# A change to a kernel

A Trainium2 kernel in raw Bass. Each change is traced through the code before it is run; then its result is given, and at the end why.

## The inputs

From the reference program:

~~~python
D_MODEL = 1024
BATCH = 1
SEQ = 512
DEPTH = 2
CONV_WIDTH = 3
A_WIDTH = D_MODEL // 2
A_HEADS = 8
B_WIDTH = D_MODEL // 2
POOL_WINDOWS = (2, 4, 8, 16)
N_POOL_GROUPS = len(POOL_WINDOWS)
POOL_GROUP = B_WIDTH // N_POOL_GROUPS
EVEN_IN = 3 * A_WIDTH + B_WIDTH
HEAD_DIM = 64
N_HEADS = D_MODEL // HEAD_DIM
DILATED_PAIRS = ((128, 1), (512, 4), (2048, 16))
N_REL_BUCKETS = 32
REL_MAX_DISTANCE = 2048
D_FF = 2816
EPS = 1e-6
MASK_VALUE = -1e30
N_EVEN = (DEPTH + 1) // 2
N_ODD = DEPTH // 2
kernel_name = "hybrid_conv_pool_dilated_attn_trunk"
_drawn_inputs = setup_inputs
def setup_inputs(seed: int = 0) -> dict:
    key = jax.random.key(seed)
    ks = jax.random.split(key, 20)
    f32 = jnp.float32
    def nrm(k, shape, scale):
        return jax.random.normal(k, shape, f32) * scale
    return {
        "x": nrm(ks[0], (BATCH, SEQ, D_MODEL), 1.0),
        "rel_bias": nrm(ks[1], (N_REL_BUCKETS, N_HEADS), 0.5),
        "even_norm": 1.0 + nrm(ks[2], (N_EVEN, D_MODEL), 0.02),
        "even_w_in": nrm(ks[3], (N_EVEN, D_MODEL, EVEN_IN), D_MODEL ** -0.5),
        "even_conv_w": nrm(ks[4], (N_EVEN, CONV_WIDTH, A_WIDTH), CONV_WIDTH ** -0.5),
        "even_pool_w": nrm(ks[5], (N_EVEN, N_POOL_GROUPS, POOL_GROUP, POOL_GROUP), POOL_GROUP ** -0.5),
        "even_pool_scale": 1.0 + nrm(ks[6], (N_EVEN, B_WIDTH), 0.02),
        "even_w_out": nrm(ks[7], (N_EVEN, D_MODEL, D_MODEL), D_MODEL ** -0.5),
        "odd_norm": 1.0 + nrm(ks[8], (N_ODD, D_MODEL), 0.02),
        "odd_w_qkv": nrm(ks[9], (N_ODD, D_MODEL, 3 * D_MODEL), D_MODEL ** -0.5),
        "odd_q_norm": 1.0 + nrm(ks[10], (N_ODD, HEAD_DIM), 0.02),
        "odd_k_norm": 1.0 + nrm(ks[11], (N_ODD, HEAD_DIM), 0.02),
        "odd_w_o": nrm(ks[12], (N_ODD, D_MODEL, D_MODEL), D_MODEL ** -0.5),
        "ffn_norm": 1.0 + nrm(ks[13], (DEPTH, D_MODEL), 0.02),
        "ffn_w_up": nrm(ks[14], (DEPTH, D_MODEL, 2 * D_FF), D_MODEL ** -0.5),
        "ffn_conv_w": nrm(ks[15], (DEPTH, CONV_WIDTH, 2 * D_FF), CONV_WIDTH ** -0.5),
        "ffn_conv_b": nrm(ks[16], (DEPTH, 2 * D_FF), 0.02),
        "ffn_w_down": nrm(ks[17], (DEPTH, D_FF, D_MODEL), D_FF ** -0.5),
    }
def setup_inputs(seed=0):
    import zlib
    import numpy as np
    out = dict(_drawn_inputs(seed))
    spreads = {}
    factors = {'even_pool_scale': 5.192,
     'odd_norm': 8.0,
     'odd_q_norm': 8.0,
     'odd_k_norm': 8.0,
     'ffn_norm': 3.309,
     'ffn_conv_b': 3.44}
    for name, (base, spread) in spreads.items():
        noise = np.random.default_rng([zlib.crc32(name.encode()), seed]).standard_normal(out[name].shape)
        drawn = base * np.exp(spread * noise) if base else spread * noise
        out[name] = __import__('jax').numpy.asarray(drawn.astype(out[name].dtype))
    for name, factor in factors.items():
        out[name] = (out[name] * factor).astype(out[name].dtype)
    return out
~~~

## The kernel

This version passes the check below. Parts that the changes do not touch are left out, as marked.

~~~python
from contextlib import ExitStack
import math
import numpy as np
import concourse.bass as bass
from concourse import mybir
F32 = mybir.dt.float32
F32R = mybir.dt.float32r
I32 = mybir.dt.int32
ALU = mybir.AluOpType
ACT = mybir.ActivationFunctionType
P = 128
SEQ = 512
D = 1024
KT = D // P
TB = SEQ // P
D_FF = 2816
FT = D_FF // P
A_WIDTH = D // 2
GROUPS = A_WIDTH // P
POOL_WINDOWS = (2, 4, 8, 16)
PAD = max(POOL_WINDOWS)
TAPS = 3
HEAD = 64
PAIRS = D // (2 * HEAD)
DILATED = ((128, 1), (512, 4), (2048, 16))
BUCKETS = 32
REL_MAX = 2048
EPS = 1e-6
MASKED = -1e30
NVEC = SEQ + 2 * P
RING = 4
SLOT = KT * P
DOWN_SPLIT = (6, 6, 5, 5)
assert sum(DOWN_SPLIT) == FT
U_IN = 0
U_OUT = U_IN + 4 * GROUPS
U_UP0 = U_OUT + KT
U_DOWN0 = U_UP0 + 2 * FT
U_QKV = U_DOWN0 + 4 * KT
U_WO = U_QKV + 4 * PAIRS
U_UP1 = U_WO + KT
U_DOWN1 = U_UP1 + 2 * FT
UNITS = U_DOWN1 + 4 * KT
assert all(u % RING == 0 for u in (U_OUT, U_UP0, U_DOWN0, U_QKV, U_WO, U_UP1, U_DOWN1, UNITS))
C_GAIN = 0
C_QK = C_GAIN + 4 * KT
C_CONVA = C_QK + 2
C_PSCALE = C_CONVA + TAPS * GROUPS
C_FFN = C_PSCALE + GROUPS
C_ONE = C_FFN + 2 * FT * 8
C_HEAD = C_ONE + 1
C_INV = C_HEAD + 2
C_IDENT = C_INV + GROUPS * PAD
NPAR = C_IDENT + P
MIX = 0
POOLED = 8
POOLW = 12
QT = 8
KTILE = 12
KREST = 8
VT = 10
PT = 16
VW = 4 * HEAD
SCORES = sum(P * (b + 1) for b in range(TB))
PACK = [(3, 0, 512), (2, 512, 384), (0, 896, 128), (1, 1024, 256)]
MAGIC = float(0x5F3759DF)
WARM = 3
def relative_bucket(dist):
    exact = BUCKETS // 2
    if dist < exact:
        return dist
    large = exact + int(math.log(dist / exact) / math.log(REL_MAX / exact) * (BUCKETS - exact))
    return min(large, BUCKETS - 1)
def shape_constants():
    onehot = np.zeros((BUCKETS, NVEC), np.float32)
    count = np.full((2 * PAIRS, NVEC), MASKED, np.float32)
    for y in range(P - 1, P - 1 + SEQ):
        dist = y - (P - 1)
        n = sum(dist % dil == 0 and dist <= window for window, dil in DILATED)
        if n:
            onehot[relative_bucket(dist), y] = 1.0
            count[:, y] = math.log(n)
    return onehot, count
class Steps:
    def __init__(self, eng, sem):
        self.eng, self.sem, self.base, self.n = eng, sem, 0, 0
    def link(self, instruction):
        self.n += 1
        instruction.then_inc(self.sem, 1)
        self.eng.wait_ge(self.sem, self.base + self.n)
    def loop(self, i, first, per):
        self.before = self.base + self.n
        self.base, self.n, self.per = self.before + (i - first) * per, 0, per
    def end(self, rounds):
        assert self.n == self.per, (self.n, self.per)
        self.base, self.n = self.before + rounds * self.per, 0
def trunk(nc, xt, params, onehot, count, rel, poolw, w_in, w_out, w_up, w_down, w_qkv, w_o, out):
    bias_rows = nc.dram_tensor("bias_rows", [2 * PAIRS, NVEC], F32, kind="Internal").ap()
    with ExitStack() as ctx:
        def sb(name, shape, dt=F32):
            return ctx.enter_context(nc.sbuf_tensor(name, shape, dt))
        def sem(name):
            return ctx.enter_context(nc.semaphore(name))
        x = sb("x", [P, KT, SEQ])
        xh = sb("xh", [P, KT, SEQ], F32R)
        xl = sb("xl", [P, KT, SEQ], F32R)
        bh = sb("bh", [P, FT, SEQ], F32R)
        bl = sb("bl", [P, FT, SEQ], F32R)
        raw = [sb(f"raw{s}", [P, SLOT]) for s in range(RING)]
        wh = [sb(f"wh{s}", [P, SLOT], F32R) for s in range(RING)]
        wl = [sb(f"wl{s}", [P, SLOT], F32R) for s in range(RING)]
# ... lines 112 to 115 left out
        acc = sb("acc", [P, SEQ])
# ... lines 117 to 122 left out
        def tiles(sizes):
            at, views = 0, []
            for n in sizes:
                views.append(work[:, at:at + n])
                at += n
            assert at <= 6200
            return views
# ... lines 130 to 138 left out
        sq_first = [sq[:], pooled, cs, pin[:, 0:SEQ]]
# ... lines 140 to 144 left out
        bank = [ctx.enter_context(nc.psum_tensor(f"bank{b}", [P, SEQ], F32)) for b in range(4)]
        spt = ctx.enter_context(nc.psum_tensor("spt", [P, 3 * SEQ], F32))
        obank = ctx.enter_context(nc.psum_tensor("obank", [P, SEQ], F32))
        rbank = [spt[:, 0:SEQ], spt[:, SEQ:2 * SEQ]]
        nbank = spt[:, 2 * SEQ:3 * SEQ]
        mbank = bank[3]
        s_par = sem("s_par")
        s_par_b = sem("s_par_b")
        s_warm = sem("s_warm")
        s_xin = [sem(f"s_xin{n}") for n in range(4)]
        s_pool = sem("s_pool")
        s_setup = sem("s_setup")
        s_bvmm = sem("s_bvmm")
        s_bv = sem("s_bv")
        s_rows = sem("s_rows")
        s_raw = [sem(f"s_raw{s}") for s in range(RING)]
        s_raw_a = sem("s_raw_a")
        s_hi_a = sem("s_hi_a")
        s_lo_a = sem("s_lo_a")
        s_hi = sem("s_hi")
        s_lo = sem("s_lo")
        s_unit = sem("s_unit")
        s_x = sem("s_x")
        s_xh = sem("s_xh")
        s_xl = sem("s_xl")
# ... lines 170 to 224 left out
        s_store = sem("s_store")
        def col(c):
            return par[:, bass.ds(c, 1)] if not isinstance(c, int) else par[:, c:c + 1]
        def tile(buf, k):
            if isinstance(k, int):
                return buf[:, k, :]
            return buf[:, bass.ds(k, 1), :].rearrange("p a t -> p (a t)")
        def plain(ap):
            return ap.bitcast(F32)
        ident = par[:, C_IDENT:C_IDENT + P]
        def half(h):
            return slice(h * HEAD, (h + 1) * HEAD)
        def spread(view, dims):
            return bass.AP(tensor=view.tensor, offset=view.offset, ap=[view.ap[0]] + dims)
        bhf = bh[:, :, :].rearrange("p a t -> p (a t)")
        blf = bl[:, :, :].rearrange("p a t -> p (a t)")
        def v_tile(parity):
            at = VT * SEQ + parity * TB * VW
            return blf[:, at:at + TB * VW]
        def v_heads(parity, lo):
            start, step = (HEAD, HEAD) if lo else (0, 3 * HEAD)
            return spread(v_tile(parity)[:, start:start + 1], [[VW, TB], [step, 2], [1, HEAD]])
# ... lines 247 to 252 left out
        def _(sp):
            def load(u, s, dst, src, first=False):
                if not first:
                    sp.wait_ge(s_lo, u - RING + 1)
                sp.dma_start(dst, src).then_inc(s_raw[s], 16)
            def pick(w, i):
                return w[bass.ds(i, 1)].rearrange("a p n -> (a p) n")
            def x_load(n):
                sp.dma_start(x[:, 2 * n:2 * n + 2, :], xt[:, 2 * n:2 * n + 2, :]).then_inc(s_xin[n], 16)
            sp.dma_start(par[:, 0:C_FFN], params[:, 0:C_FFN]).then_inc(s_par, 16)
            x_load(0)
            sp.dma_start(raw[0][:, 0:SLOT // 2], w_in[0, :, 0:SLOT // 2]).then_inc(s_raw_a, 16)
            load(0, 0, raw[0][:, SLOT // 2:], w_in[0, :, SLOT // 2:], True)
            x_load(1)
            load(1, 1, raw[1][:], w_in[1], True)
            x_load(2)
            x_load(3)
            load(2, 2, raw[2][:], w_in[2], True)
            sp.dma_start(par[:, C_FFN:], params[:, C_FFN:]).then_inc(s_par_b, 16)
            load(3, 3, raw[3][:], w_in[3], True)
            for dst, src in ((oh_sb[0:BUCKETS, :], onehot), (cnt_sb[0:2 * PAIRS, :], count),
                             (rel_sb[0:BUCKETS, :], rel)):
                sp.dma_start(dst, src).then_inc(s_setup, 16)
            sp.dma_start(poolraw, poolw).then_inc(s_pool, 16)
            sp.wait_ge(s_lo_a, 2)
            with sp.Fori(1, GROUPS) as i:
                for s in range(RING):
                    load(U_IN + i * 4 + s, s, raw[s][:], pick(w_in, i * 4 + s))
            def residual_loads(base, w):
                with sp.Fori(0, KT // RING) as i:
                    for s in range(RING):
                        load(base + i * 4 + s, s, raw[s][:], pick(w, i * 4 + s))
            def ffn_loads(layer, up, down):
                with sp.Fori(0, FT // 2) as i:
                    for s in range(RING):
                        load(up + i * 4 + s, s, raw[s][:], pick(w_up, i * 4 + (layer * 2 * FT + s)))
                with sp.Fori(0, KT) as i:
                    at = 0
                    for s, n in enumerate(DOWN_SPLIT):
                        load(down + i * 4 + s, s, raw[s][:, 0:n * P],
                             pick(w_down[:, :, at * P:(at + n) * P], i + layer * KT))
                        at += n
# ... lines 295 to 302 left out
            for n in range(KT):
                sp.wait_ge(s_x, 3 * KT + n + 1)
                sp.dma_start(out[n], x[:, n, :]).then_inc(s_store, 16)
            sp.wait_ge(s_store, 16 * KT)
        @block.gpsimd
        def _(pool):
            def rest(u, s):
                pool.wait_ge(s_hi, u + 1)
                nc.gpsimd.tensor_tensor(wl[s][:], raw[s][:], plain(wh[s][:]), ALU.subtract).then_inc(s_lo, 1)
            for s in range(2):
                pool.wait_ge(s_hi, s + 1)
                second = slice(SLOT // 2, SLOT)
                nc.gpsimd.tensor_tensor(wl[s][:, second], raw[s][:, second], plain(wh[s][:, second]),
                                        ALU.subtract).then_inc(s_lo, 1)
            for s in range(2, RING):
                rest(s, s)
            with pool.Fori(1, UNITS // RING) as i:
                for s in range(RING):
                    rest(i * RING + s, s)
        @block.scalar
        def _(act):
            def round_unit(q, s, first=False):
                act.wait_ge(s_raw[s], (q + 1) * 16)
                if not first:
                    act.wait_ge(s_unit, q * RING + (s - RING + 1))
                nc.scalar.activation(wh[s][:], raw[s][:], ACT.Copy).then_inc(s_hi, 1)
            def ahead(base, i, j, per=RING):
                round_unit(base // RING + i * (per // RING) + (j + 3) // RING, (j + 3) % RING)
            def round_first(k):
                act.wait_ge(s_xin[k // 2], 16)
                nc.scalar.activation(xh[:, k, :], x[:, k, :], ACT.Copy, scale=col(C_GAIN + k)).then_inc(s_xh, 1)
            def square_first(k):
                if k >= len(sq_first):
                    act.wait_ge(s_acc, k - len(sq_first) + 2)
                nc.scalar.activation(sq_first[k % len(sq_first)], x[:, k, :], ACT.Square).then_inc(s_sq, 1)
            def prep(norm, k):
                act.wait_ge(s_x, k + ((norm - 1) * KT + 1))
                act.wait_ge(s_acc, k + (norm * (KT + 1) + 1))
                nc.scalar.activation(tile(xh, k), tile(x, k), ACT.Copy,
                                     scale=col(k + (C_GAIN + norm * KT))).then_inc(s_xh, 1)
                nc.scalar.activation(sq[:], tile(x, k), ACT.Square).then_inc(s_sq, 1)
            def keep_rstd(norm):
                act.wait_ge(s_bc, norm + 1)
                nc.scalar.activation(rstd[:], nbank, ACT.Copy).then_inc(s_rstd, 1)
            act.wait_ge(s_small, 1)
            nc.scalar.activation(spare[:], gate[:], ACT.Copy)
            act.wait_ge(s_par, 16)
            round_first(0)
            act.wait_ge(s_raw_a, 16)
            nc.scalar.activation(wh[0][:, 0:SLOT // 2], raw[0][:, 0:SLOT // 2], ACT.Copy).then_inc(s_hi_a, 1)
            round_first(1)
            act.wait_ge(s_raw[0], 16)
            nc.scalar.activation(wh[0][:, SLOT // 2:], raw[0][:, SLOT // 2:], ACT.Copy).then_inc(s_hi, 1)
            round_first(2)
            round_first(3)
            round_unit(0, 1, True)
            for k in range(4, KT):
                round_first(k)
            round_unit(0, 2, True)
            for k in range(KT):
                square_first(k)
                if k == 3:
                    round_unit(0, 3, True)
            act.wait_ge(s_par_b, 16)
            act.wait_ge(s_pool, 16)
            nc.scalar.activation(bh[:, POOLW, :], poolraw, ACT.Copy).then_inc(s_pwh, 1)
            for g in range(GROUPS):
                if g == 0:
                    keep_rstd(0)
# ... lines 372 to 375 left out
                nc.scalar.activation(cv, zc[:, 2:], ACT.Copy,
                                     scale=col(C_CONVA + TAPS * g + 2)).then_inc(s_cv, 1)
                ahead(U_IN, g, 2)
                act.wait_ge(s_ya, g + 1)
                nc.scalar.activation(bh[:, MIX + g, :], ya, ACT.Copy).then_inc(s_yah, 1)
                ahead(U_IN, g, 3)
                act.wait_ge(s_pd, g + 1)
                nc.scalar.activation(bh[:, POOLED + g, :], pooled, ACT.Copy).then_inc(s_pdh, 1)
                if g == 0:
                    act.wait_ge(s_bv, 1)
                    act.dma_start(bias_rows, bv_sb[0:2 * PAIRS, :]).then_inc(s_rows, 16)
            for g in range(GROUPS):
                act.wait_ge(s_yb, g + 1)
                nc.scalar.activation(bh[:, MIX + GROUPS + g, :], bank[g][:], ACT.Copy,
                                     scale=col(C_PSCALE + g)).then_inc(s_ybh, 1)
            def residual(norm, base):
                steps = range(KT) if norm == 1 else (None, 2, 3, 4, None, 5, 6, 7)
                for n, m in enumerate(steps):
                    if m is not None:
                        ahead(base, m // RING, m % RING)
                    if n:
                        prep(norm, n - 1)
                prep(norm, KT - 1)
            def ffn(layer, up, down):
                keep = 2 * layer + 1
                def hidden(i, j, first=False):
                    f = i * 2 + (layer * FT + j)
                    c = C_FFN + layer * FT * 8 + j * 8
# ... lines 404 to 409 left out
                    nc.scalar.activation(ug, zg[j][:, 2:], ACT.Identity, bias=col(i * 16 + (c + 3)),
                                         scale=col(i * 16 + (c + 2))).then_inc(s_id, 1)
                    ahead(up, i, 2 * j + 1)
                    act.wait_ge(s_z, f * 2 + 2)
                    nc.scalar.activation(uu[j], zu[j][:, 2:], ACT.Identity, bias=col(i * 16 + (c + 7)),
                                         scale=col(i * 16 + (c + 6))).then_inc(s_id, 1)
                    if not first:
                        act.wait_ge(s_h, f)
# ... lines 418 to 491 left out
            def keep_w_o():
                act.wait_ge(s_lo, U_WO + 1)
                at = slice((KT - 1) * P, KT * P)
                nc.scalar.activation(kept_h[:], plain(wh[0][:, at]), ACT.Copy).then_inc(s_kept, 1)
                nc.scalar.activation(kept_l[:], plain(wl[0][:, at]), ACT.Copy).then_inc(s_kept, 1)
            def round_output(pair, h):
                rows = half(h)
                act.wait_ge(s_pv, pair * 2 + (h + 1))
                nc.scalar.activation(tile(bh, pair + MIX)[rows, :], obank[rows, :],
                                     ACT.Copy).then_inc(s_oh, 1)
            def squares(p, which, parity):
                act.wait_ge(s_unit, p * 4 + (U_QKV + which + 1))
                if not (isinstance(p, int) and p == 0):
                    act.wait_ge(s_st, p)
                nc.scalar.activation((sqq, sqk)[which], bank[which][:], ACT.Square).then_inc(s_qs, 1)
                if not (isinstance(p, int) and p == 0):
                    act.wait_ge(s_ql, p * 4 + (2 * which - 2))
                gain = gqs[:] if which == 0 else col(C_QK + 1)
                nc.scalar.activation((qg, kg)[which], bank[which][:], ACT.Copy,
                                     scale=gain).then_inc(s_qs, 1)
            def exponentials(head, h, pair):
                for n, (b, at, w) in enumerate(PACK):
                    act.wait_ge(s_neg, head * 4 + (n + 1))
                    nc.scalar.activation(sc[:, at:at + w], sc[:, at:at + w], ACT.Exp,
                                         bias=nmax[:, b:b + 1], scale=-1.0,
                                         accum_out=den[:, b:b + 1]).then_inc(s_e, 1)
                if not isinstance(pair, int) or pair < PAIRS - 1:
                    bias_load(h, pair + 1)
            def bias_load(h, pair):
                row = bias_rows[bass.ds(pair * 2 + h, 1), 0:1] if not isinstance(pair, int) else \
                    bias_rows[2 * pair + h:2 * pair + h + 1, 0:1]
                src = bass.AP(tensor=row.tensor, offset=row.offset, ap=[[1, P], [1, SEQ]])
                act.dma_start(toep[h], src).then_inc(s_t[h], 16)
            def round_pt(head):
                act.wait_ge(s_pt, head + 1)
                for at, end in ((0, SEQ), (SEQ, SCORES)):
                    nc.scalar.activation(pth[:, at:end], spt[:, at:end], ACT.Copy).then_inc(s_pth, 1)
            nc.scalar.activation(spare[:], gqs[:], ACT.Exp)
            act.wait_ge(s_rows, 16)
# ... lines 531 to 542 left out
        def _(dve):
            steps = Steps(dve, s_small)
            link = steps.link
            def rsqrt(width, finish):
                v, half, t = (small[:, n, 0:width] for n in range(3))
                y = small[:, 4, 0:width]
                g = guess[:, 0:width]
                link(nc.vector.tensor_scalar(g, v.bitcast(I32), -0.5, MAGIC, ALU.mult, ALU.add))
                link(nc.vector.tensor_scalar(half, v, -0.5, None, ALU.mult))
                last = g.bitcast(F32)
                for n in range(3):
                    link(nc.vector.tensor_tensor(t, last, last, ALU.mult))
                    link(nc.vector.tensor_tensor(t, t, half, ALU.mult))
                    if n < 2:
                        link(nc.vector.scalar_tensor_tensor(y, t, 1.5, last, ALU.add, ALU.mult))
                    last = y
                finish(t, y)
            def clear_acc():
                nc.vector.memset(acc[:], 0.0).then_inc(s_acc, 1)
            def prep(norm, k):
                rest_x(norm, k)
                add_squares(norm, k, sq[:])
            def rest_x(norm, k):
                dve.wait_ge(s_xh, k + (norm * KT + 1))
                nc.vector.scalar_tensor_tensor(tile(xl, k), tile(x, k), col(k + (C_GAIN + norm * KT)),
                                               plain(tile(xh, k)), ALU.mult, ALU.subtract).then_inc(s_xl, 1)
            def add_squares(norm, k, squares):
                dve.wait_ge(s_sq, k + (norm * KT + 1))
                dve.wait_ge(s_acc, k + (norm * (KT + 1) + 1))
                nc.vector.tensor_tensor(acc[:], acc[:], squares, ALU.add).then_inc(s_acc, 1)
            def norm_rsqrt(norm):
                dve.wait_ge(s_ms, norm + 1)
                link(nc.vector.tensor_scalar(small[:, 0, 0:TB], nbank[:, 0:TB], EPS, None, ALU.add))
                if norm == 2:
                    link(nc.vector.tensor_scalar(epsv[:], small[:, 0, 0:TB], EPS, None, ALU.mult))
                rsqrt(TB, lambda t, y: nc.vector.scalar_tensor_tensor(
                    small[:, 3, 0:TB], t, 1.5, y, ALU.add, ALU.mult).then_inc(s_rn, 1))
            def rest_half(u):
                first = slice(0, SLOT // 2)
                nc.vector.tensor_tensor(wl[u][:, first], raw[u][:, first], plain(wh[u][:, first]),
                                        ALU.subtract).then_inc(s_lo_a, 1)
            link(nc.vector.memset(gate[:], 0.0))
            clear_acc()
            dve.wait_ge(s_par, 16)
            link(nc.vector.tensor_scalar(gqs[:], col(C_QK), HEAD ** -0.5, None, ALU.mult))
            rest_x(0, 0)
            dve.wait_ge(s_hi_a, 1)
            rest_half(0)
            for k in range(1, 4):
                rest_x(0, k)
            dve.wait_ge(s_hi, 2)
            rest_half(1)
            for k in range(4, KT):
                rest_x(0, k)
            dve.wait_ge(s_warm, 1)
            for k in range(KT):
                add_squares(0, k, sq_first[k % len(sq_first)])
            norm_rsqrt(0)
            dve.wait_ge(s_setup, 48)
            dve.wait_ge(s_bvmm, 2)
            heads = 2 * PAIRS
            link(nc.vector.tensor_tensor(bv_sb[0:heads, 0:SEQ], obank[0:heads, :],
# ... lines 605 to 610 left out
            dve.wait_ge(s_pwh, 1)
            nc.vector.tensor_tensor(bl[:, POOLW, :], poolraw, plain(bh[:, POOLW, :]),
                                    ALU.subtract).then_inc(s_pwl, 1)
            dve.wait_ge(s_rstd, 1)
            for g in range(GROUPS):
                def scaled(dst, j):
                    dve.wait_ge(s_unit, U_IN + 4 * g + j + 1)
                    return nc.vector.tensor_tensor(dst, bank[j][:], rstd[:], ALU.mult)
                scaled(hs, 0).then_inc(s_inev, 1)
                scaled(cs, 1).then_inc(s_inev, 1)
                dve.wait_ge(s_inev, 4 * g + 2)
                nc.vector.tensor_tensor(zc[:, 2:], hs, cs, ALU.mult).then_inc(s_zc, 1)
                dve.wait_ge(s_cv, g + 1)
                for tap in (1, 0):
# ... lines 625 to 627 left out
                dve.wait_ge(s_inev, 4 * g + 3)
                nc.vector.tensor_tensor(ya, cs, cv, ALU.mult).then_inc(s_ya, 1)
                dve.wait_ge(s_yah, g + 1)
                nc.vector.tensor_tensor(bl[:, MIX + g, :], ya, plain(bh[:, MIX + g, :]),
                                        ALU.subtract).then_inc(s_yal, 1)
                scaled(pin[:, PAD:], 3).then_inc(s_inev, 1)
                dve.wait_ge(s_inev, 4 * g + 4)
# ... lines 635 to 644 left out
                nc.vector.tensor_tensor(pooled[:, 0:PAD], small[:, 0, :], pin[:, PAD:2 * PAD],
                                        ALU.subtract).then_inc(s_pd, 1)
                dve.wait_ge(s_pdh, g + 1)
                nc.vector.tensor_tensor(bl[:, POOLED + g, :], pooled, plain(bh[:, POOLED + g, :]),
                                        ALU.subtract).then_inc(s_pdl, 1)
            for g in range(GROUPS):
                dve.wait_ge(s_ybh, g + 1)
                nc.vector.scalar_tensor_tensor(bl[:, MIX + GROUPS + g, :], bank[g][:], col(C_PSCALE + g),
                                               plain(bh[:, MIX + GROUPS + g, :]),
                                               ALU.mult, ALU.subtract).then_inc(s_ybl, 1)
            def add_residual(n, used, block_bank, done=s_unit):
                dve.wait_ge(done, used)
                nc.vector.tensor_tensor(tile(x, n), block_bank, tile(x, n), ALU.add).then_inc(s_x, 1)
            def start_norm(norm):
                dve.wait_ge(s_ms, norm)
                clear_acc()
            def residual(phase, base):
                start_norm(phase + 1)
                for n in range(KT):
                    early = phase == 2 and n < RING
                    if early and n == 0:
                        add_residual(n, 1, bank[n][:], s_wo0)
                    else:
                        add_residual(n, base + n + 1, bank[n][:] if early else rbank[n % 2])
                    if n:
                        prep(phase + 1, n - 1)
                prep(phase + 1, KT - 1)
                norm_rsqrt(phase + 1)
# ... lines 673 to 693 left out
                def finish(f, j):
                    dve.wait_ge(s_silu, f)
                    dve.wait_ge(s_t0, f * 2)
                    if not isinstance(f, int) or f > 1:
                        dve.wait_ge(s_hl, f - 1)
                    nc.vector.tensor_tensor(hf, sg, uu[j], ALU.mult).then_inc(s_h, 1)
                def rest(f, k):
                    dve.wait_ge(s_hh, f)
                    nc.vector.tensor_tensor(tile(bl, k), hf, plain(tile(bh, k)), ALU.subtract).then_inc(s_hl, 1)
# ... lines 703 to 726 left out
            def scores(head, h, p):
                dve.wait_ge(s_t[h], p * 16)
                dve.wait_ge(s_s, head + 1)
                nc.vector.memset(gate[:], 0.0)
                for b, at, w in PACK:
                    u = w - 1
                    nc.vector.tensor_tensor_reduce(
                        sc[:, at:at + w], spt[:, at:at + w], toep[h][:, u::-1], -1.0, 3e38, ALU.add, ALU.min,
                        nmax[:, b:b + 1]).then_inc(s_neg, 1)
            def probabilities(head):
                dve.wait_ge(s_e, head * 4 + 4)
                link(nc.vector.reciprocal(rden[:], den[:]))
                for b, at, w in PACK:
                    nc.vector.tensor_scalar(sc[:, at:at + w], sc[:, at:at + w], rden[:, b:b + 1],
                                            None, ALU.mult).then_inc(s_p, 1)
            def rest_pt(head):
                for n, (at, end) in enumerate(((0, SEQ), (SEQ, SCORES))):
                    dve.wait_ge(s_pth, head * 2 + (n + 1))
                    nc.vector.tensor_tensor(ptl[:, at:end], spt[:, at:end], plain(pth[:, at:end]),
                                            ALU.subtract).then_inc(s_ptl, 1)
# ... lines 747 to 794 left out
            def rest_output(pair, h):
                rows = half(h)
                dve.wait_ge(s_oh, pair * 2 + (h + 1))
                if h or not isinstance(pair, int) or pair:
                    dve.wait_ge(s_ol, pair * 2 + h)
                nc.vector.tensor_tensor(left_over[rows, :], obank[rows, :],
                                        plain(tile(bh, pair + MIX)[rows, :]), ALU.subtract).then_inc(s_of, 1)
                dve.wait_ge(s_of, pair * 2 + (h + 1))
                nc.vector.tensor_tensor(tile(bl, pair + MIX)[rows, :], obank[half(1 - h), :],
                                        left_over[rows, :], ALU.add).then_inc(s_ol, 1)
            def widen(which):
                c = which * 2 * TB
                t, y = (spread(small[:, n, c:c + 1], [[1, 2 * TB], [0, HEAD]]) for n in (2, 4))
                wide = (rq, rk)[which].rearrange("q (c e) -> q c e", e=HEAD)
                nc.vector.scalar_tensor_tensor(wide, t, 1.5, y, ALU.add, ALU.mult).then_inc(s_r, 1)
            def normalise(p, which, parity):
                dve.wait_ge(s_rb, p * 2 + (which + 1))
                dve.wait_ge(s_qs, p * 4 + (2 * which + 2))
                buf = (qg, kg)[which]
                nc.vector.tensor_tensor(buf, mbank[:], buf, ALU.mult).then_inc(s_qn, 1)
# ... lines 815 to 827 left out
        def _(pe):
            mm = nc.tensor.matmul
            def product(dst, s, at, hi, lo, first, last):
                w = slice(at * P, (at + 1) * P)
                mm(dst, wh[s][:, w], hi, start=first, stop=False)
                mm(dst, wh[s][:, w], lo, start=False, stop=False)
                return mm(dst, wl[s][:, w], hi, start=False, stop=last)
            def unit_ready(u):
                pe.wait_ge(s_lo, u + 1)
            def project(dst, u, s, buf_h=xh, buf_l=xl, at=0):
                unit_ready(u)
                for k in range(KT):
                    last = product(dst, s, k, buf_h[:, at + k, :], buf_l[:, at + k, :], k == 0, k == KT - 1)
                last.then_inc(s_unit, 1)
            def norm_stats(norm):
                pe.wait_ge(s_acc, (norm + 1) * (KT + 1))
                for b in range(TB):
                    last = mm(nbank[:, b:b + 1], acc[:, b * P:(b + 1) * P], col(C_ONE), start=True, stop=True)
                last.then_inc(s_ms, 1)
            def norm_spread(norm):
                pe.wait_ge(s_rn, norm + 1)
                for b in range(TB):
                    r = spread(small[:, 3, b:b + 1], [[0, P]])
                    last = nc.tensor.transpose(nbank[:, b * P:(b + 1) * P], r, ident)
                last.then_inc(s_bc, 1)
            def first_two(norm, u):
                for k in range(KT):
                    pe.wait_ge(s_xl, norm * KT + k + 1)
                    if k == 4:
                        norm_stats(norm)
                    if k == KT - 1:
                        norm_spread(norm)
                    for n in range(2):
                        if k == 0:
                            unit_ready(u + n)
                        last = product(bank[n][:], n, k, xh[:, k, :], xl[:, k, :], k == 0, k == KT - 1)
                        if k == KT - 1:
                            last.then_inc(s_unit, 1)
            pe.wait_ge(s_acc, 1)
            for n in range(WARM):
                last = mm(obank[:], acc[:, 0:P], acc[:], start=True, stop=True)
            last.then_inc(s_warm, 1)
            def in_part(j, k0, k1):
                for k in range(k0, k1):
                    last = product(bank[j][:], j, k, xh[:, k, :], xl[:, k, :], k == 0, k == KT - 1)
                if k1 == KT:
                    last.then_inc(s_unit, 1)
            for n in range(2):
                pe.wait_ge(s_lo_a, n + 1)
                for k in range(KT // 2):
                    if n == 0:
                        pe.wait_ge(s_xl, k + 1)
                    in_part(n, k, k + 1)
            for n in range(2):
                unit_ready(U_IN + n)
                for k in range(KT // 2, KT):
                    if n == 0:
                        pe.wait_ge(s_xl, k + 1)
                    in_part(n, k, k + 1)
            unit_ready(U_IN + 2)
            in_part(2, 0, 5)
            pe.wait_ge(s_par_b, 16)
            norm_stats(0)
            in_part(2, 5, KT)
            pe.wait_ge(s_setup, 48)
            heads = 2 * PAIRS
            mm(obank[0:heads, :], rel_sb[0:BUCKETS, :], oh_sb[0:BUCKETS, 0:SEQ], start=True, stop=True).then_inc(s_bvmm, 1)
            mm(rbank[0][0:heads, 0:NVEC - SEQ], rel_sb[0:BUCKETS, :], oh_sb[0:BUCKETS, SEQ:NVEC],
               start=True, stop=True).then_inc(s_bvmm, 1)
            unit_ready(U_IN + 3)
            in_part(3, 0, 2)
            norm_spread(0)
            in_part(3, 2, KT)
            with pe.Fori(1, GROUPS) as i:
                for j in range(4):
                    pe.wait_ge(s_inev, i * 4 + (j - 3))
                    project(bank[j][:], i * 4 + (U_IN + j), j)
            pe.wait_ge(s_bv, 1)
            unit_ready(U_OUT)
            unit_ready(U_OUT + 1)
            def out_tile(k):
                for n in range(2):
                    last = product(rbank[n], n, k, bh[:, MIX + k, :], bl[:, MIX + k, :], k == 0, k == KT - 1)
                    if k == KT - 1:
                        last.then_inc(s_unit, 1)
            for g in range(GROUPS):
                pe.wait_ge(s_yal, g + 1)
                out_tile(g)
            pe.wait_ge(s_pwl, 1)
            for g in range(GROUPS):
# ... lines 918 to 922 left out
                mm(bank[g][:], bh[:, POOLW, w], moving[1], start=False, stop=False)
                mm(bank[g][:], bl[:, POOLW, w], moving[0], start=False, stop=True).then_inc(s_yb, 1)
            for g in range(GROUPS):
                pe.wait_ge(s_ybl, g + 1)
                out_tile(GROUPS + g)
            def residual(phase, base, first=0):
                for n in range(first, KT):
                    if n >= RING + 2 or first == 2:
                        pe.wait_ge(s_x, phase * KT + n - 1)
                    project(rbank[n % 2], base + n, n % RING, bh, bl, MIX)
            residual(0, U_OUT, first=2)
            def ffn(layer, up, down):
# ... lines 935 to 938 left out
                with pe.Fori(1, FT // 2) as i:
                    for j in range(4):
                        pe.wait_ge(s_z, i * 4 + (layer * 2 * FT + j - 3))
                        project(bank[j][:], i * 4 + (up + j), j)
                def down_block(i, j, first=False):
                    k = 0
                    for s, count_ in enumerate(DOWN_SPLIT):
                        unit_ready(i * 8 + (down + 4 * j + s))
                        if first:
                            pe.wait_ge(s_hl, layer * FT + k + count_)
                        for at in range(count_):
                            last = product(rbank[j], s, at, bh[:, k, :], bl[:, k, :], k == 0, k == FT - 1)
                            k += 1
                        last.then_inc(s_unit, 1)
                down_block(0, 0, True)
                down_block(0, 1)
# ... lines 955 to 959 left out
            def qkv_part(p, which, s, k0, k1, at=0):
                for k in range(k0, k1):
                    last = product(bank[which][:], s, k - at, xh[:, k, :], xl[:, k, :], k == 0, k == KT - 1)
                return last
            def free_bank(p, which):
                if not (isinstance(p, int) and p == 0):
                    if which == 2:
                        pe.wait_ge(s_vf, p)
                    else:
                        pe.wait_ge(s_qs, p * 4 + (2 * which - 2))
            def score_blocks(head, h, parity, first=False):
                pe.wait_ge(s_ql, (head - h) * 2 + 4)
                pe.wait_ge(s_kh, (head - h) * 2 + 4)
                both, hi, rest_k = bh[:, QT + 2 * parity + h, :], bh[half(h), QT + 2 * parity + h, :], \
                    bl[half(h), KREST + parity, :]
                for n, (b, at, w) in enumerate(PACK):
                    if n < 2 and not first:
                        pe.wait_ge(s_ptl, head * 2 + (n - 1))
                    q = slice(b * P, (b + 1) * P)
                    mm(spt[:, at:at + w], both[:, q], bh[:, KTILE + 2 * parity + h, 0:w], start=True, stop=False)
                    last = mm(spt[:, at:at + w], hi[:, q], rest_k[:, 0:w], start=False, stop=True)
                last.then_inc(s_s, 1)
            def transposes(head):
                where = {b: at for b, at, _ in PACK}
                for n, (b, _, _) in enumerate(PACK):
                    pe.wait_ge(s_p, head * 4 + (n + 1))
                    for j in range(b + 1):
                        dst = where[TB - 1 - j]
                        last = nc.tensor.transpose(spt[:, dst + (b - j) * P:dst + (b - j + 1) * P],
                                                   sc[:, where[b] + j * P:where[b] + (j + 1) * P], ident)
                last.then_inc(s_pt, 1)
# ... lines 991 to 1063 left out
            def turn_v(pair):
                pe.wait_ge(s_vf, pair + 1)
                pe.wait_ge(s_qn, pair * 2 + 2)
                for n in range(TB):
                    last = nc.tensor.transpose(mbank[:, n * P:(n + 1) * P], vf[:, n * P:(n + 1) * P], ident)
                last.then_inc(s_vt, 1)
            def spread_norm(p, which):
                pe.wait_ge(s_r, p * 2 + (which + 1))
                if which:
                    pe.wait_ge(s_qn, p * 2 + 1)
                for n in range(TB):
                    last = nc.tensor.transpose(mbank[:, n * P:(n + 1) * P],
                                               (rq, rk)[which][:, n * P:(n + 1) * P], ident)
                last.then_inc(s_rb, 1)
# ... lines 1078 to 1082 left out
            def wo_part(n, k0, k1):
                if k0 == 0:
                    unit_ready(U_WO + n)
                for k in range(k0, k1):
                    pe.wait_ge(s_ol, 2 * k + 2)
                    last = product(bank[n][:], n, k, bh[:, MIX + k, :], bl[:, MIX + k, :], k == 0, k == KT - 1)
                if k1 == (KT if n else KT - 1):
                    last.then_inc(s_unit, 1)
# ... lines 1091 to 1128 left out
def column_tiles(w):
    k, n = w.shape
    return w.reshape(k // P, P, n // P, P).transpose(2, 1, 0, 3).reshape(n // P, P, k)
# ... lines 1132 to 1149 left out
def build(nc, shapes):
    ins = [nc.dram_tensor(name, shape, F32, kind="ExternalInput").ap() for name, shape in shapes.items()]
    out = nc.dram_tensor("out_t", [KT, P, SEQ], F32, kind="ExternalOutput").ap()
    trunk(nc, *ins, out)
# ... lines 1154 to 1171 left out
        "w_in": tiles_in[[0, 2, 1, 3]].transpose(1, 0, 2, 3).reshape(4 * GROUPS, P, D),
# ... lines 1173 to 1185 left out
~~~

## The check

Each version is built for the chip and then run in the instruction-level simulator with its race detector on. The run must end, and the outputs must be finite and agree with the reference within bounds. A version can fail by a data race, a semaphore race, a deadlock, NaN or inf, wrong values, a read of memory that it has not written, or a refusal by the build. The simulator fills memory that was never written with NaN and refuses most reads of bytes that still belong to an earlier tile. The race detector takes semaphore waits and drains, with what follows from them, as order. Queue order serves between TensorE's matmuls and transposes, except in the row-tile case below; on another engine it does not order a compute instruction's write after an earlier compute instruction's read, whatever the distance. It also counts as data races, when nothing orders them, two engines on one PSUM bank and 32-partition quadrant, reads included; two matmuls from different row tiles of one tiling mode into one bank and quadrant; and two Pool instructions in which different Q7 cores both read or both write the same 16 partitions, the cores being counted from each operand's start partition. A wait on an engine's compute instruction covers its earlier compute instructions. Most reads of SBUF or PSUM bytes last written under another tensor's name are refused, padding included.

## Change 1, to the kernel above

~~~diff
--- before.py
+++ after.py
@@ -64,7 +64,7 @@
 SCORES = sum(P * (b + 1) for b in range(TB))
 PACK = [(3, 0, 512), (2, 512, 384), (0, 896, 128), (1, 1024, 256)]
 MAGIC = float(0x5F3759DF)
-WARM = 3
+WARM = 4
 def relative_bucket(dist):
     exact = BUCKETS // 2
     if dist < exact:
@@ -151,16 +151,17 @@
         s_par = sem("s_par")
         s_par_b = sem("s_par_b")
         s_warm = sem("s_warm")
-        s_xin = [sem(f"s_xin{n}") for n in range(4)]
+        s_xin = [sem(f"s_xin{n}") for n in range(KT)]
         s_pool = sem("s_pool")
         s_setup = sem("s_setup")
         s_bvmm = sem("s_bvmm")
         s_bv = sem("s_bv")
         s_rows = sem("s_rows")
         s_raw = [sem(f"s_raw{s}") for s in range(RING)]
-        s_raw_a = sem("s_raw_a")
-        s_hi_a = sem("s_hi_a")
-        s_lo_a = sem("s_lo_a")
+        s_raw_a = [sem("s_raw_a0"), sem("s_raw_a1")]
+        s_hi_a = [sem("s_hi_a0"), sem("s_hi_a1")]
+        s_lo_a = [sem("s_lo_a0"), sem("s_lo_a1")]
+        s_first = sem("s_first")
         s_hi = sem("s_hi")
         s_lo = sem("s_lo")
         s_unit = sem("s_unit")
@@ -232,6 +233,8 @@
         def plain(ap):
             return ap.bitcast(F32)
         ident = par[:, C_IDENT:C_IDENT + P]
+        def chunk(buf, kk):
+            return buf[:].rearrange("p (j k n) -> p j k n", j=4, k=2)[:, :, kk, :]
         def half(h):
             return slice(h * HEAD, (h + 1) * HEAD)
         def spread(view, dims):
@@ -257,24 +260,34 @@
                 sp.dma_start(dst, src).then_inc(s_raw[s], 16)
             def pick(w, i):
                 return w[bass.ds(i, 1)].rearrange("a p n -> (a p) n")
-            def x_load(n):
-                sp.dma_start(x[:, 2 * n:2 * n + 2, :], xt[:, 2 * n:2 * n + 2, :]).then_inc(s_xin[n], 16)
+            def x_load(k):
+                sp.dma_start(x[:, k, :], xt[:, k, :]).then_inc(s_xin[k], 16)
+            def first_rows(k0, k1):
+                return w_in[0:4, :, k0 * P:k1 * P].rearrange("j p n -> p j n")
+            def half_load(u, kk, done):
+                sp.dma_start(chunk(raw[u], kk), first_rows(2 * u + kk, 2 * u + kk + 1)).then_inc(done, 16)
+            def pair_load(u):
+                dst = raw[u][:].rearrange("p (j n) -> p j n", j=4)
+                sp.dma_start(dst, first_rows(2 * u, 2 * u + 2)).then_inc(s_raw[u], 16)
             sp.dma_start(par[:, 0:C_FFN], params[:, 0:C_FFN]).then_inc(s_par, 16)
-            x_load(0)
-            sp.dma_start(raw[0][:, 0:SLOT // 2], w_in[0, :, 0:SLOT // 2]).then_inc(s_raw_a, 16)
-            load(0, 0, raw[0][:, SLOT // 2:], w_in[0, :, SLOT // 2:], True)
-            x_load(1)
-            load(1, 1, raw[1][:], w_in[1], True)
-            x_load(2)
-            x_load(3)
-            load(2, 2, raw[2][:], w_in[2], True)
+            for u in range(2):
+                x_load(2 * u)
+                half_load(u, 0, s_raw_a[u])
+                x_load(2 * u + 1)
+                half_load(u, 1, s_raw[u])
+            x_load(4)
+            pair_load(2)
+            x_load(5)
             sp.dma_start(par[:, C_FFN:], params[:, C_FFN:]).then_inc(s_par_b, 16)
-            load(3, 3, raw[3][:], w_in[3], True)
+            x_load(6)
+            x_load(7)
+            pair_load(3)
             for dst, src in ((oh_sb[0:BUCKETS, :], onehot), (cnt_sb[0:2 * PAIRS, :], count),
                              (rel_sb[0:BUCKETS, :], rel)):
                 sp.dma_start(dst, src).then_inc(s_setup, 16)
             sp.dma_start(poolraw, poolw).then_inc(s_pool, 16)
-            sp.wait_ge(s_lo_a, 2)
+            for u in range(2):
+                sp.wait_ge(s_lo_a[u], 1)
             with sp.Fori(1, GROUPS) as i:
                 for s in range(RING):
                     load(U_IN + i * 4 + s, s, raw[s][:], pick(w_in, i * 4 + s))
@@ -309,11 +322,15 @@
             def rest(u, s):
                 pool.wait_ge(s_hi, u + 1)
                 nc.gpsimd.tensor_tensor(wl[s][:], raw[s][:], plain(wh[s][:]), ALU.subtract).then_inc(s_lo, 1)
-            for s in range(2):
-                pool.wait_ge(s_hi, s + 1)
-                second = slice(SLOT // 2, SLOT)
-                nc.gpsimd.tensor_tensor(wl[s][:, second], raw[s][:, second], plain(wh[s][:, second]),
-                                        ALU.subtract).then_inc(s_lo, 1)
+            def rest_first(u, kk):
+                return nc.gpsimd.tensor_tensor(chunk(wl[u], kk), chunk(raw[u], kk), plain(chunk(wh[u], kk)),
+                                               ALU.subtract)
+            pool.wait_ge(s_hi, 1)
+            rest_first(0, 1).then_inc(s_lo, 1)
+            pool.wait_ge(s_hi_a[1], 1)
+            rest_first(1, 0).then_inc(s_lo_a[1], 1)
+            pool.wait_ge(s_hi, 2)
+            rest_first(1, 1).then_inc(s_lo, 1)
             for s in range(2, RING):
                 rest(s, s)
             with pool.Fori(1, UNITS // RING) as i:
@@ -329,7 +346,7 @@
             def ahead(base, i, j, per=RING):
                 round_unit(base // RING + i * (per // RING) + (j + 3) // RING, (j + 3) % RING)
             def round_first(k):
-                act.wait_ge(s_xin[k // 2], 16)
+                act.wait_ge(s_xin[k], 16)
                 nc.scalar.activation(xh[:, k, :], x[:, k, :], ACT.Copy, scale=col(C_GAIN + k)).then_inc(s_xh, 1)
             def square_first(k):
                 if k >= len(sq_first):
@@ -346,23 +363,30 @@
                 nc.scalar.activation(rstd[:], nbank, ACT.Copy).then_inc(s_rstd, 1)
             act.wait_ge(s_small, 1)
             nc.scalar.activation(spare[:], gate[:], ACT.Copy)
+            def round_chunk(u, kk):
+                return nc.scalar.activation(chunk(wh[u], kk), chunk(raw[u], kk), ACT.Copy)
             act.wait_ge(s_par, 16)
             round_first(0)
-            act.wait_ge(s_raw_a, 16)
-            nc.scalar.activation(wh[0][:, 0:SLOT // 2], raw[0][:, 0:SLOT // 2], ACT.Copy).then_inc(s_hi_a, 1)
             round_first(1)
             act.wait_ge(s_raw[0], 16)
-            nc.scalar.activation(wh[0][:, SLOT // 2:], raw[0][:, SLOT // 2:], ACT.Copy).then_inc(s_hi, 1)
+            round_chunk(0, 1).then_inc(s_hi, 1)
+            square_first(0)
             round_first(2)
+            act.wait_ge(s_raw_a[1], 16)
+            round_chunk(1, 0).then_inc(s_hi_a[1], 1)
+            square_first(1)
             round_first(3)
-            round_unit(0, 1, True)
-            for k in range(4, KT):
+            act.wait_ge(s_raw[1], 16)
+            round_chunk(1, 1).then_inc(s_hi, 1)
+            square_first(2)
+            round_first(4)
+            round_unit(0, 2, True)
+            square_first(3)
+            for k in range(5, KT):
                 round_first(k)
-            round_unit(0, 2, True)
-            for k in range(KT):
-                square_first(k)
-                if k == 3:
-                    round_unit(0, 3, True)
+                square_first(k - 1)
+            square_first(KT - 1)
+            round_unit(0, 3, True)
             act.wait_ge(s_par_b, 16)
             act.wait_ge(s_pool, 16)
             nc.scalar.activation(bh[:, POOLW, :], poolraw, ACT.Copy).then_inc(s_pwh, 1)
@@ -577,25 +601,22 @@
                     link(nc.vector.tensor_scalar(epsv[:], small[:, 0, 0:TB], EPS, None, ALU.mult))
                 rsqrt(TB, lambda t, y: nc.vector.scalar_tensor_tensor(
                     small[:, 3, 0:TB], t, 1.5, y, ALU.add, ALU.mult).then_inc(s_rn, 1))
-            def rest_half(u):
-                first = slice(0, SLOT // 2)
-                nc.vector.tensor_tensor(wl[u][:, first], raw[u][:, first], plain(wh[u][:, first]),
-                                        ALU.subtract).then_inc(s_lo_a, 1)
             link(nc.vector.memset(gate[:], 0.0))
             clear_acc()
             dve.wait_ge(s_par, 16)
             link(nc.vector.tensor_scalar(gqs[:], col(C_QK), HEAD ** -0.5, None, ALU.mult))
+            dve.wait_ge(s_raw_a[0], 16)
+            nc.vector.tensor_copy(chunk(wh[0], 0), chunk(raw[0], 0)).then_inc(s_hi_a[0], 1)
             rest_x(0, 0)
-            dve.wait_ge(s_hi_a, 1)
-            rest_half(0)
-            for k in range(1, 4):
+            dve.wait_ge(s_hi_a[0], 1)
+            nc.vector.tensor_tensor(chunk(wl[0], 0), chunk(raw[0], 0), plain(chunk(wh[0], 0)),
+                                    ALU.subtract).then_inc(s_lo_a[0], 1)
+            rest_x(0, 1)
+            dve.wait_ge(s_warm, 1)
+            for k in range(2, KT):
                 rest_x(0, k)
-            dve.wait_ge(s_hi, 2)
-            rest_half(1)
-            for k in range(4, KT):
-                rest_x(0, k)
-            dve.wait_ge(s_warm, 1)
-            for k in range(KT):
+                add_squares(0, k - 2, sq_first[(k - 2) % len(sq_first)])
+            for k in range(KT - 2, KT):
                 add_squares(0, k, sq_first[k % len(sq_first)])
             norm_rsqrt(0)
             dve.wait_ge(s_setup, 48)
@@ -614,7 +635,10 @@
             dve.wait_ge(s_rstd, 1)
             for g in range(GROUPS):
                 def scaled(dst, j):
-                    dve.wait_ge(s_unit, U_IN + 4 * g + j + 1)
+                    if g == 0 and j < 3:
+                        dve.wait_ge(s_first, j + 1)
+                    else:
+                        dve.wait_ge(s_unit, U_IN + 4 * g + j + 1)
                     return nc.vector.tensor_tensor(dst, bank[j][:], rstd[:], ALU.mult)
                 scaled(hs, 0).then_inc(s_inev, 1)
                 scaled(cs, 1).then_inc(s_inev, 1)
@@ -865,39 +889,51 @@
                             last.then_inc(s_unit, 1)
             pe.wait_ge(s_acc, 1)
             for n in range(WARM):
-                last = mm(obank[:], acc[:, 0:P], acc[:], start=True, stop=True)
+                last = mm(obank[:, 0:SEQ // 2], acc[:, 0:P], acc[:, 0:SEQ // 2], start=True, stop=True)
             last.then_inc(s_warm, 1)
-            def in_part(j, k0, k1):
-                for k in range(k0, k1):
-                    last = product(bank[j][:], j, k, xh[:, k, :], xl[:, k, :], k == 0, k == KT - 1)
-                if k1 == KT:
+            def first_weight(buf, j, k):
+                at = (2 * j + k % 2) * P
+                return buf[k // 2][:, at:at + P]
+            for k in range(KT - 2):
+                early = k < 4 and k % 2 == 0
+                pe.wait_ge(s_xh, k + 1)
+                if early:
+                    pe.wait_ge(s_hi_a[k // 2], 1)
+                else:
+                    pe.wait_ge(s_hi, k // 2 + 1)
+                for j in range(4):
+                    mm(bank[j][:], first_weight(wh, j, k), xh[:, k, :], start=k == 0, stop=False)
+                pe.wait_ge(s_xl, k + 1)
+                for j in range(4):
+                    mm(bank[j][:], first_weight(wh, j, k), xl[:, k, :], start=False, stop=False)
+                if early:
+                    pe.wait_ge(s_lo_a[k // 2], 1)
+                else:
+                    unit_ready(U_IN + k // 2)
+                for j in range(4):
+                    last = mm(bank[j][:], first_weight(wl, j, k), xh[:, k, :], start=False, stop=False)
+                if k % 2:
                     last.then_inc(s_unit, 1)
-            for n in range(2):
-                pe.wait_ge(s_lo_a, n + 1)
-                for k in range(KT // 2):
-                    if n == 0:
-                        pe.wait_ge(s_xl, k + 1)
-                    in_part(n, k, k + 1)
-            for n in range(2):
-                unit_ready(U_IN + n)
-                for k in range(KT // 2, KT):
-                    if n == 0:
-                        pe.wait_ge(s_xl, k + 1)
-                    in_part(n, k, k + 1)
-            unit_ready(U_IN + 2)
-            in_part(2, 0, 5)
+            def first_end(j):
+                for k in range(KT - 2, KT):
+                    mm(bank[j][:], first_weight(wh, j, k), xh[:, k, :], start=False, stop=False)
+                    mm(bank[j][:], first_weight(wh, j, k), xl[:, k, :], start=False, stop=False)
+                    last = mm(bank[j][:], first_weight(wl, j, k), xh[:, k, :], start=False, stop=k == KT - 1)
+                last.then_inc(s_first if j < 3 else s_unit, 1)
+            pe.wait_ge(s_xl, KT)
+            unit_ready(U_IN + 3)
+            first_end(0)
             pe.wait_ge(s_par_b, 16)
             norm_stats(0)
-            in_part(2, 5, KT)
+            first_end(1)
             pe.wait_ge(s_setup, 48)
             heads = 2 * PAIRS
             mm(obank[0:heads, :], rel_sb[0:BUCKETS, :], oh_sb[0:BUCKETS, 0:SEQ], start=True, stop=True).then_inc(s_bvmm, 1)
             mm(rbank[0][0:heads, 0:NVEC - SEQ], rel_sb[0:BUCKETS, :], oh_sb[0:BUCKETS, SEQ:NVEC],
                start=True, stop=True).then_inc(s_bvmm, 1)
-            unit_ready(U_IN + 3)
-            in_part(3, 0, 2)
+            first_end(2)
             norm_spread(0)
-            in_part(3, 2, KT)
+            first_end(3)
             with pe.Fori(1, GROUPS) as i:
                 for j in range(4):
                     pe.wait_ge(s_inev, i * 4 + (j - 3))
~~~

### Trace

**Step 1. The hunks, in order.**
- `WARM` goes from 3 to 4.
- Semaphores: `s_xin` has `KT` = 8 entries. `s_raw_a`, `s_hi_a` and `s_lo_a` become pairs. `s_first` is new. That is eight more.
- `chunk(buf, kk)` is a [P, 4, 128] view of a 1024-column slot.
- SP: x is loaded by single tiles; `raw[0..3]` receive `w_in[0:4]` by K tiles; SP waits on both `s_lo_a`.
- Pool: three chunk subtractions into `wl[0]` and `wl[1]`.
- ACT: `round_first` is re-indexed, chunks are rounded, squares are interleaved.
- DVE: it rounds chunk (0,0), subtracts it, and interleaves `rest_x` with `add_squares`.
- `scaled` waits on `s_first` for g = 0, j < 3.
- PE: warm matmuls narrow to 256 columns; the first group runs K-outer over `bank[0..3]`, then `first_end(j)`.

**Step 2. Is each weight where PE reads it?** `first_rows(k0, k1)` takes `w_in[0:4, :, k0*P:k1*P]`. `column_tiles` lays a unit out as [tile, p, ktile*128+n], so this is K tile k0 for four output tiles. `chunk` puts output tile j, half kk, at column 256j + 128kk. `first_weight` reads `(2 * j + k % 2) * P` of `buf[k // 2]`. For j=2, k=3: raw[1], column 640, loaded by `half_load(1, 1)` at 512+128 = 640. For j=3, k=6: raw[3], column 768; `pair_load(3)` gives row j=3 columns 768..1023 with K tiles 6 and 7. The data and the shapes (4·2·128 = 1024) match.

**Step 3. Who fills the slots before their first read?** `raw[0]` chunk 0 signals `s_raw_a[0]`, which DVE awaits. Chunk 1 signals `s_raw[0]`, which ACT awaits. `raw[1]` uses `s_raw_a[1]` and `s_raw[1]`, both awaited by ACT. Slots 2 and 3 go through `round_unit(0, 2/3, True)`, waiting for 16. Each semaphore has one DMA in flight. The full 16 means landed data by the Trainium skill's DMA page, so the partial-count trap does not arise.

**Step 4. s_hi and s_lo counts.** ACT raises `s_hi` at chunk (0,1), chunk (1,1), unit 2, unit 3: 1, 2, 3, 4. Pool waits for 1, `s_hi_a[1]`, 2, 3, 4, and raises `s_lo` to 1, 2, 3, 4. PE needs: k=1 `s_hi` 1 and `s_lo` 1; k=3 both 2; k=4 and 5 both 3; the tail needs `s_lo` 4. For k=0 and 2 it waits on `s_hi_a[k//2]` and `s_lo_a[k//2]`. The pair members have one producer each: DVE for entry 0, Pool for entry 1. No mixed increments arise.

**Step 5. Does DVE read its own unfinished rounding?** `tensor_copy` into `chunk(wh[0], 0)` increments `s_hi_a[0]`, and `dve.wait_ge(s_hi_a[0], 1)` precedes the subtraction. The copy writes F32R from F32 in SBUF, the same output type DVE already writes into `xl` and `wl`. The subtraction takes the remainder from whatever was rounded.

**Step 6. May SP overwrite raw[0] while chunk 0 is being read?** Unit 4 waits `s_lo` ≥ 1, which covers only Pool's chunk 1. The extra `sp.wait_ge(s_lo_a[u], 1)` covers DVE's chunk 0 and Pool's chunk (1,0). ACT's reads precede through `s_hi`. Closed.

**Step 7. May ACT overwrite wh[0] while PE needs it?** `round_unit(1, 0)` waits `s_unit` ≥ 4 + (0-4+1) = 1. PE raises `s_unit` to 1 on the last `wl` matmul of k=1, the last user of slot 0. Slots 1 and 2 finish at k=3 and k=5 with 2 and 3. Slot 3 is read through `first_end(3)`, which gives 4, and unit 7 waits for 4. DVE's and Pool's accesses precede through PE's waits. Pool's later `wl` writes follow `s_hi` 5 and up. The total of four keeps every later `s_unit` target.

**Step 8. Could DVE read a bank too early?** At g=0, `s_unit` 1..3 no longer mean bank completion. `scaled` waits `s_first` j+1, raised by `first_end(j)`; j=3 waits `s_unit` 4, raised by `first_end(3)`. PE writes other banks meanwhile. The looped `project` then waits `s_inev` 1 before touching `bank[0]`.

**Step 9. Accumulation flags.** Only k=0 has `start=k == 0`, once per bank; four groups stay open in four separate banks. The interposed `norm_stats`, rel-bias matmuls and `norm_spread` write `nbank`, `obank` and `rbank[0]`, none of them those banks. By the skill's PSUM page `first_mm` clears only its own bank, so no partial sum is lost. `stop` comes at k=7.

**Step 10. Squares.** Four buffers rotate. `square_first(4)` waits `s_acc` ≥ 2, meaning add 0 is done; `square_first(7)` waits 5, meaning add 3 is done. Each square follows `round_first` of its own tile, which waited `s_xin[k]`. DVE at k=2 does `rest_x(0, 2)` then add 0; at k=7 add 5; then 6 and 7. Each add waits for its square and for the preceding `s_acc`. The memset on `acc` and the warm reads precede by `s_acc` and `dve.wait_ge(s_warm, 1)`.

**Step 11. Is there a cycle?** ACT's `square_first(4)` needs add 0, which needs `s_xh` 3, `s_sq` 1 and `s_warm`; all are issued earlier. `round_first(7)` follows `square_first(5)`, which needs add 1, at DVE k=3 with `s_xh` 4. Initial SP loads have no waits. PE needs all eight `xl`, and DVE reaches them without any PE result except warm. `norm_stats` needs `s_acc` 9, from adds that await ACT's squares, the adds before them and `s_warm`. `norm_spread` needs `s_rn`, computed before DVE waits for `s_bvmm`. No cycle.

**Step 12. Later reuse of cs, pooled and the square area.** `scaled(cs, 1)` writes `cs` after `norm_rsqrt(0)`, whose `s_ms` wait follows `s_acc` 9, so the read of square 6 has completed.

**Step 13. Warm matmuls and parameters.** Warm uses columns 0..255 of `acc`, written by the memset, and of `obank`. The rel-bias matmul rewrites all 512 columns for its 16 partitions before DVE reads them. `C_ONE` and `ident` are read after `s_par_b`.

**Step 14. Legality.** The Pool chunk operands are all SBUF, start at partition 0 and have 3-D views. Eight extra semaphores sit below the 256 on the core, of which some are reserved, on the printed declarations. The left-out `ffn`, `first_two` and `hidden` lines are not needed here.

**Step 15. Weighing.** No fault was found. The riskiest new access is the reload of `raw[0]` over the chunk DVE reads, closed by `sp.wait_ge(s_lo_a[u], 1)`; next is `bank[0..2]` at g=0, closed by `dve.wait_ge(s_first, j + 1)`. The forecast is a pass.

Verdict before the run: it passes the check (chance of passing: 90 in 100).

### Result

The version passed the check. It also gave the right result on a Trainium2 chip.

## Why change 1 passed

A near version failed with a semaphore race:

~~~text
SemaphoreRace: Activation (I-496) increments semaphore 130:s_xh from 1 to 2 and is not ordered after DVE (I-1617)'s wait for it >= 1, which can be met by DVE (I-1615) (incremented it to 1) and also by this update: on hardware the wait may pass after either.
~~~

From that version to this one:

~~~diff
--- before.py
+++ after.py
@@ -160,5 +160,5 @@
         s_raw = [sem(f"s_raw{s}") for s in range(RING)]
         s_raw_a = [sem("s_raw_a0"), sem("s_raw_a1")]
-        s_hi_a = sem("s_hi_a")
+        s_hi_a = [sem("s_hi_a0"), sem("s_hi_a1")]
         s_lo_a = [sem("s_lo_a0"), sem("s_lo_a1")]
         s_first = sem("s_first")
@@ -328,5 +328,5 @@
             pool.wait_ge(s_hi, 1)
             rest_first(0, 1).then_inc(s_lo, 1)
-            pool.wait_ge(s_hi_a, 2)
+            pool.wait_ge(s_hi_a[1], 1)
             rest_first(1, 0).then_inc(s_lo_a[1], 1)
             pool.wait_ge(s_hi, 2)
@@ -366,7 +366,6 @@
             def round_chunk(u, kk):
                 return nc.scalar.activation(chunk(wh[u], kk), chunk(raw[u], kk), ACT.Copy)
-            act.wait_ge(s_raw_a[0], 16)
-            round_chunk(0, 0).then_inc(s_hi_a, 1)
             act.wait_ge(s_par, 16)
+            round_first(0)
             round_first(1)
             act.wait_ge(s_raw[0], 16)
@@ -375,5 +374,5 @@
             round_first(2)
             act.wait_ge(s_raw_a[1], 16)
-            round_chunk(1, 0).then_inc(s_hi_a, 1)
+            round_chunk(1, 0).then_inc(s_hi_a[1], 1)
             square_first(1)
             round_first(3)
@@ -607,8 +606,8 @@
             dve.wait_ge(s_par, 16)
             link(nc.vector.tensor_scalar(gqs[:], col(C_QK), HEAD ** -0.5, None, ALU.mult))
-            dve.wait_ge(s_xin[0], 16)
-            nc.vector.tensor_scalar(xh[:, 0, :], x[:, 0, :], col(C_GAIN), None, ALU.mult).then_inc(s_xh, 1)
+            dve.wait_ge(s_raw_a[0], 16)
+            nc.vector.tensor_copy(chunk(wh[0], 0), chunk(raw[0], 0)).then_inc(s_hi_a[0], 1)
             rest_x(0, 0)
-            dve.wait_ge(s_hi_a, 1)
+            dve.wait_ge(s_hi_a[0], 1)
             nc.vector.tensor_tensor(chunk(wl[0], 0), chunk(raw[0], 0), plain(chunk(wh[0], 0)),
                                     ALU.subtract).then_inc(s_lo_a[0], 1)
@@ -900,5 +899,5 @@
                 pe.wait_ge(s_xh, k + 1)
                 if early:
-                    pe.wait_ge(s_hi_a, k // 2 + 1)
+                    pe.wait_ge(s_hi_a[k // 2], 1)
                 else:
                     pe.wait_ge(s_hi, k // 2 + 1)
~~~

The split of early work between ACT and DVE is the delicate part. `s_xh` is a running count: `rest_x` waits `k + (norm * KT + 1)` and PE waits `s_xh, k + 1`, each taking the count as naming tile k.

In this version ACT alone raises it, through `round_first(0)`, then `round_first(1)`. Value 1 can only mean that tile 0 is written. DVE instead takes a weight chunk and signals `s_hi_a[0]`, which has no other producer.

In the near version DVE wrote `xh[:, 0, :]` and raised `s_xh`, while ACT's `round_first(1)` raised it too, with no wait between them. The message shows it: ACT's update from 1 to 2 is not ordered after DVE's wait for >= 1, which either update can meet. Nor is it ordered after DVE's increment to 1, which would also have made it safe.

Had ACT come first, DVE and PE could have passed before tile 0 was complete. The Trainium skill's VectorE page says that the drain does not make a same-engine read-after-write safe, so wrong data on a chip would then be possible (not run).

The trace in hindsight. The forecast was right. Steps 4, 7 and 8 carry it: counts of `s_hi`, `s_lo` and `s_unit`, and the new `s_first` wait. Recounting finds the counts right, but one statement in step 4 false: it names Pool as the producer of entry 1 of both pairs. Pool raises only `s_lo_a[1]`; ACT raises `s_hi_a[1]`, through `round_chunk(1, 0)`. Each entry still has a single producer, so the conclusion of that step stands. One gap remains: step 4 checks producers for `s_hi_a` and `s_lo_a`, but no step asks who raises `s_xh`, where the near version broke; step 11 only uses its values. Step 14 estimated the semaphore total from printed declarations with some left out; the accepted build settles that doubt, as it does the legality of the chunk operands.

To carry over. When the first items of a pipeline move between engines, list every engine that raises each counting semaphore, and check that each awaited value can be reached only by the intended writes.
